# Head-by-head expert selection for the first token block, with the expert gathers started as soon as the first indices are known

A Trainium2 kernel in Tile, reviewed for correctness before it was run.

## The reference

~~~python
import jax, jax.numpy as jnp
from jax import lax
import numpy as np
D_MODEL = 1024
BATCH = 1
SEQ = 1024
DEPTH = 1
PLE_DIM = 256
SB_HEADS = 8
SB_HEAD_DIM = 64
SB_WIDTH = SB_HEADS * SB_HEAD_DIM
SB_BLOCK = 128
ML_HEADS = 4
ML_HEAD_DIM = 128
ML_WIDTH = ML_HEADS * ML_HEAD_DIM
ML_CHUNK = 128
CONV_WIDTH = 4
PEER_HEADS = 8
PEER_KEYS = 128
PEER_EXPERTS = PEER_KEYS * PEER_KEYS
PEER_QDIM = 256
PEER_HALF = PEER_QDIM // 2
PEER_TOPK = 16
PEER_BLOCK = 128
ALPHA = (2.0 * DEPTH) ** 0.25
BETA = (8.0 * DEPTH) ** -0.25
LN_EPS = 1e-5
IN_SIZES = (SB_WIDTH, SB_WIDTH, SB_WIDTH, ML_WIDTH, ML_WIDTH, ML_WIDTH, ML_WIDTH, ML_HEADS, ML_HEADS, D_MODEL, D_MODEL)
IN_WIDTH = sum(IN_SIZES)
kernel_name = 'hybrid_stickbreak_mlstm_peer_deepnorm'
def layer_norm(x, g, b):
    xf = x.astype(jnp.float32)
    mu = jnp.mean(xf, axis=-1, keepdims=True)
    var = jnp.mean(jnp.square(xf - mu), axis=-1, keepdims=True)
    return ((xf - mu) * lax.rsqrt(var + LN_EPS) * g + b).astype(x.dtype)
def split_heads(t, n_heads):
    b, s, _ = t.shape
    return t.reshape(b, s, n_heads, -1).transpose(0, 2, 1, 3)
def merge_heads(t):
    b, h, s, d = t.shape
    return t.transpose(0, 2, 1, 3).reshape(b, s, h * d)
def causal_conv(x, w, b):
    k_w = w.shape[0]
    s = x.shape[1]
    xp = jnp.pad(x, ((0, 0), (k_w - 1, 0), (0, 0)))
    y = b
    for j in range(k_w):
        y = y + w[j] * xp[:, k_w - 1 - j:k_w - 1 - j + s]
    return y
def stick_breaking_attention(q, k, v):
    s_len, dh = q.shape[2], q.shape[3]
    scale = dh ** -0.5
    outs = []
    for blk in range(s_len // SB_BLOCK):
        t0 = blk * SB_BLOCK
        kl = t0 + SB_BLOCK
        z = jnp.einsum('bhtd,bhsd->bhts', q[:, :, t0:kl], k[:, :, :kl]).astype(jnp.float32) * scale
        t_idx = t0 + jnp.arange(SB_BLOCK)[:, None]
        s_idx = jnp.arange(kl)[None, :]
        causal = s_idx < t_idx
        log_beta = jax.nn.log_sigmoid(z)
        log_one_minus = jnp.where(causal, jax.nn.log_sigmoid(-z), 0.0)
        tail = lax.cumsum(log_one_minus, axis=3, reverse=True) - log_one_minus
        w = jnp.where(causal, jnp.exp(log_beta + tail), 0.0)
        outs.append(jnp.einsum('bhts,bhsd->bhtd', w.astype(v.dtype), v[:, :, :kl]))
    return jnp.concatenate(outs, axis=2)
def mlstm_chunkwise(q, k, v, log_i, log_f):
    b_, h_, s_len, d = q.shape
    L = ML_CHUNK
    nc = s_len // L
    f32 = jnp.float32
    q = q.astype(f32).reshape(b_, h_, nc, L, d)
    k = (k.astype(f32) * d ** -0.5).reshape(b_, h_, nc, L, d)
    v = v.astype(f32).reshape(b_, h_, nc, L, d)
    li = log_i.reshape(b_, h_, nc, L)
    bcum = jnp.cumsum(log_f.reshape(b_, h_, nc, L), axis=-1)
    b_last = bcum[..., -1]
    w_end = b_last[..., None] - bcum + li
    m_loc = jnp.max(w_end, axis=-1)
    e_end = jnp.exp(w_end - m_loc[..., None])
    c_loc = jnp.einsum('bhcsd,bhcse->bhcde', e_end[..., None] * v, k)
    n_loc = jnp.einsum('bhcs,bhcse->bhce', e_end, k)
    def step(carry, inp):
        c_st, n_st, m_st = carry
        cl, nl, ml, bl = inp
        m_new = jnp.maximum(bl + m_st, ml)
        a = jnp.exp(bl + m_st - m_new)
        g = jnp.exp(ml - m_new)
        c_new = a[..., None, None] * c_st + g[..., None, None] * cl
        n_new = a[..., None] * n_st + g[..., None] * nl
        return (c_new, n_new, m_new), (c_st, n_st, m_st)
    init = (jnp.zeros((b_, h_, d, d), f32), jnp.zeros((b_, h_, d), f32), jnp.zeros((b_, h_), f32))
    xs = (jnp.moveaxis(c_loc, 2, 0), jnp.moveaxis(n_loc, 2, 0), jnp.moveaxis(m_loc, 2, 0), jnp.moveaxis(b_last, 2, 0))
    _, (c_prev, n_prev, m_prev) = lax.scan(step, init, xs)
    c_prev = jnp.moveaxis(c_prev, 0, 2)
    n_prev = jnp.moveaxis(n_prev, 0, 2)
    m_prev = jnp.moveaxis(m_prev, 0, 2)
    d_log = bcum[..., :, None] - bcum[..., None, :] + li[..., None, :]
    tri = jnp.tril(jnp.ones((L, L), dtype=bool))
    d_log = jnp.where(tri, d_log, -jnp.inf)
    inter_log = bcum + m_prev[..., None]
    m_t = jnp.maximum(inter_log, jnp.max(d_log, axis=-1))
    a_t = jnp.exp(inter_log - m_t)
    s_w = jnp.einsum('bhctd,bhcsd->bhcts', q, k) * jnp.exp(d_log - m_t[..., None])
    num = a_t[..., None] * jnp.einsum('bhcde,bhcte->bhctd', c_prev, q) + jnp.einsum('bhcts,bhcsd->bhctd', s_w, v)
    den = a_t * jnp.einsum('bhce,bhcte->bhct', n_prev, q) + jnp.sum(s_w, axis=-1)
    h = num / jnp.maximum(jnp.abs(den), jnp.exp(-m_t))[..., None]
    return h.reshape(b_, h_, s_len, d)
def token_mixer(h, w_in, b_igate, b_fgate, conv_w, conv_b, w_branch_sb, w_branch_ml, w_out):
    proj = h @ w_in
    offs = []
    acc = 0
    for sz in IN_SIZES[:-1]:
        acc += sz
        offs.append(acc)
    sb_q, sb_k, sb_v, ml_q, ml_k, ml_v, ml_o, ml_i, ml_f, gate_sb, gate_ml = jnp.split(proj, offs, axis=-1)
    o_sb = merge_heads(stick_breaking_attention(split_heads(sb_q, SB_HEADS), split_heads(sb_k, SB_HEADS), split_heads(sb_v, SB_HEADS)))
    qk = jax.nn.silu(causal_conv(jnp.concatenate([ml_q, ml_k], axis=-1), conv_w, conv_b))
    ml_q, ml_k = jnp.split(qk, 2, axis=-1)
    log_i = (ml_i + b_igate).astype(jnp.float32).transpose(0, 2, 1)
    log_f = jax.nn.log_sigmoid((ml_f + b_fgate).astype(jnp.float32)).transpose(0, 2, 1)
    h_ml = mlstm_chunkwise(split_heads(ml_q, ML_HEADS), split_heads(ml_k, ML_HEADS), split_heads(ml_v, ML_HEADS), log_i, log_f)
    o_ml = jax.nn.sigmoid(ml_o) * merge_heads(h_ml).astype(h.dtype)
    y = jax.nn.sigmoid(gate_sb) * (o_sb @ w_branch_sb) + jax.nn.sigmoid(gate_ml) * (o_ml @ w_branch_ml)
    return y @ w_out
def peer_ffn(h, wq, k1, k2, u_tab, v_tab):
    b_, s_len, d = h.shape
    q = (h @ wq).astype(jnp.float32).reshape(b_, s_len, PEER_HEADS, 2, PEER_HALF)
    s1 = jnp.einsum('bshd,nd->bshn', q[..., 0, :], k1.astype(jnp.float32))
    s2 = jnp.einsum('bshd,nd->bshn', q[..., 1, :], k2.astype(jnp.float32))
    v1, i1 = lax.top_k(s1, PEER_TOPK)
    v2, i2 = lax.top_k(s2, PEER_TOPK)
    cand = (v1[..., :, None] + v2[..., None, :]).reshape(b_, s_len, PEER_HEADS, PEER_TOPK * PEER_TOPK)
    cidx = (i1[..., :, None] * PEER_KEYS + i2[..., None, :]).reshape(b_, s_len, PEER_HEADS, PEER_TOPK * PEER_TOPK)
    top_s, pos = lax.top_k(cand, PEER_TOPK)
    idx = jnp.take_along_axis(cidx, pos, axis=-1)
    gates = jax.nn.softmax(top_s, axis=-1).astype(h.dtype)
    nb = s_len // PEER_BLOCK
    def blockify(t):
        return jnp.moveaxis(t.reshape((b_, nb, PEER_BLOCK) + t.shape[2:]), 1, 0)
    def expert_block(args):
        hb, ib, gb = args
        ue = jnp.take(u_tab, ib, axis=0)
        act = jax.nn.gelu(jnp.einsum('btd,bthkd->bthk', hb, ue), approximate=False)
        ve = jnp.take(v_tab, ib, axis=0)
        return jnp.einsum('bthk,bthkd->btd', gb * act, ve)
    out = lax.map(expert_block, (blockify(h), blockify(idx), blockify(gates)))
    return jnp.moveaxis(out, 0, 1).reshape(b_, s_len, d)
def setup_inputs(seed: int = 0) -> dict:
    key = jax.random.key(seed)
    ks = jax.random.split(key, 24)
    f32 = jnp.float32
    nrm = lambda k, shape, s: jax.random.normal(k, shape, f32) * s
    dn = DEPTH
    b_f = jnp.broadcast_to(jnp.linspace(3.0, 6.0, ML_HEADS, dtype=f32), (dn, ML_HEADS)) + nrm(ks[5], (dn, ML_HEADS), 0.01)
    return {
        'x': nrm(ks[0], (BATCH, SEQ, D_MODEL), 1.0),
        'p': nrm(ks[1], (DEPTH, BATCH, SEQ, PLE_DIM), 1.0),
        'ln0_g': 1.0 + nrm(ks[2], (D_MODEL,), 0.01),
        'ln0_b': nrm(ks[3], (D_MODEL,), 0.01),
        'w_in': nrm(ks[4], (dn, D_MODEL, IN_WIDTH), D_MODEL ** -0.5),
        'b_igate': nrm(ks[6], (dn, ML_HEADS), 0.1),
        'b_fgate': b_f,
        'conv_w': nrm(ks[7], (dn, CONV_WIDTH, 2 * ML_WIDTH), CONV_WIDTH ** -0.5),
        'conv_b': nrm(ks[8], (dn, 2 * ML_WIDTH), 0.01),
        'w_branch_sb': nrm(ks[9], (dn, SB_WIDTH, D_MODEL), BETA * SB_WIDTH ** -0.5),
        'w_branch_ml': nrm(ks[10], (dn, ML_WIDTH, D_MODEL), BETA * ML_WIDTH ** -0.5),
        'w_out': nrm(ks[11], (dn, D_MODEL, D_MODEL), BETA * D_MODEL ** -0.5),
        'ln1_g': 1.0 + nrm(ks[12], (dn, D_MODEL), 0.01),
        'ln1_b': nrm(ks[13], (dn, D_MODEL), 0.01),
        'peer_wq': nrm(ks[14], (dn, D_MODEL, PEER_HEADS * PEER_QDIM), D_MODEL ** -0.5),
        'peer_k1': nrm(ks[15], (dn, PEER_KEYS, PEER_HALF), PEER_HALF ** -0.5),
        'peer_k2': nrm(ks[16], (dn, PEER_KEYS, PEER_HALF), PEER_HALF ** -0.5),
        'peer_u': nrm(ks[17], (dn, PEER_EXPERTS, D_MODEL), D_MODEL ** -0.5),
        'peer_v': nrm(ks[18], (dn, PEER_EXPERTS, D_MODEL), BETA * PEER_HEADS ** -0.5),
        'w_ple_gate': nrm(ks[19], (dn, D_MODEL, D_MODEL), D_MODEL ** -0.5),
        'w_ple': nrm(ks[20], (dn, PLE_DIM, D_MODEL), PLE_DIM ** -0.5),
        'ln2_g': 1.0 + nrm(ks[21], (dn, D_MODEL), 0.01),
        'ln2_b': nrm(ks[22], (dn, D_MODEL), 0.01),
    }
def reference(x, p, ln0_g, ln0_b, w_in, b_igate, b_fgate, conv_w, conv_b, w_branch_sb, w_branch_ml, w_out, ln1_g, ln1_b, peer_wq, peer_k1, peer_k2, peer_u, peer_v, w_ple_gate, w_ple, ln2_g, ln2_b):
    h = layer_norm(x, ln0_g, ln0_b)
    for i in range(DEPTH):
        mix = token_mixer(h, w_in[i], b_igate[i], b_fgate[i], conv_w[i], conv_b[i], w_branch_sb[i], w_branch_ml[i], w_out[i])
        h = layer_norm(ALPHA * h + mix, ln1_g[i], ln1_b[i])
        ffn = peer_ffn(h, peer_wq[i], peer_k1[i], peer_k2[i], peer_u[i], peer_v[i])
        ple = jax.nn.sigmoid(h @ w_ple_gate[i]) * (p[i] @ w_ple[i])
        h = layer_norm(ALPHA * h + ffn + ple, ln2_g[i], ln2_b[i])
    return h
_first_inputs = setup_inputs
def setup_inputs(seed=0):
    import zlib
    import numpy as np
    out = dict(_first_inputs(seed))
    spreads = {}
    factors = {'ln0_g': 17.97,
     'ln0_b': 19.489,
     'b_igate': 200.0,
     'b_fgate': 3.303,
     'conv_w': 65.822,
     'conv_b': 200.0,
     'ln1_g': 64.355,
     'ln1_b': 60.958,
     'ln2_g': 165.886,
     'ln2_b': 170.67,
     'w_ple_gate': 3.327}
    for name, (base, spread) in spreads.items():
        noise = np.random.default_rng([zlib.crc32(name.encode()), seed]).standard_normal(out[name].shape)
        drawn = base * np.exp(spread * noise) if base else spread * noise
        out[name] = __import__('jax').numpy.asarray(drawn.astype(out[name].dtype))
    for name, factor in factors.items():
        out[name] = (out[name] * factor).astype(out[name].dtype)
    return out
_drawn_inputs = setup_inputs
def setup_inputs(seed=0):
    import zlib
    import numpy as np
    out = dict(_drawn_inputs(seed))
    spreads = {}
    factors = {'p': 6.481,
     'conv_b': 8.0,
     'w_ple_gate': 8.0,
     'w_ple': 6.495,
     'ln2_g': 5.494,
     'ln2_b': 5.493}
    for name, (base, spread) in spreads.items():
        noise = np.random.default_rng([zlib.crc32(name.encode()), seed]).standard_normal(out[name].shape)
        drawn = base * np.exp(spread * noise) if base else spread * noise
        out[name] = __import__('jax').numpy.asarray(drawn.astype(out[name].dtype))
    for name, factor in factors.items():
        out[name] = (out[name] * factor).astype(out[name].dtype)
    return out
~~~

## The kernel before

This version passed the check below.

Parts that the change does not touch are left out, as marked.

~~~python
import math
from contextlib import ExitStack
from itertools import chain
import concourse.bass as bass
import concourse.tile as tile
from concourse import mybir
from concourse._compat import with_exitstack
from concourse.masks import make_identity
F32 = mybir.dt.float32
F32R = mybir.dt.float32r
U32 = mybir.dt.uint32
U16 = mybir.dt.uint16
AF = mybir.ActivationFunctionType
OP = mybir.AluOpType
AX = mybir.AxisListType
D = 1024
S = 1024
P = 128
NTB = S // P
NH = 8
NM = 4
NE = 16384
ALPHA = 2.0 ** 0.25
LN_EPS = 1e-5
NEG = -(2.0 ** 100)
LOW = -3.0e38
ROW_US = 1.15
CD = 20
ED = 1
K = 6
ORDER = [(0, 1), (2, 3, 4)]
# ... lines 32 to 34 left out
NCS = 7
RANKS = [(0, 0, 1, 16), (16, 1, 2, 8), (24, 2, 3, 5), (29, 3, 4, 4), (33, 4, 5, 3), (36, 5, 8, 2), (42, 8, 16, 1)]
NC50 = 50
STEP = 32768.0
def _classes():
    r, to = [], 0
    for lo in range(0, 16, 4):
        blocks = []
        for a0 in range(lo + 4):
            b0, b1 = lo // (a0 + 1), (lo + 4) // (a0 + 1)
            if b0 == b1:
                continue
            of, first, _, nb = [x for x in RANKS if x[1] <= a0 < x[2]][0]
            if blocks and blocks[-1][3] == a0 and blocks[-1][4:6] == (b0, b1) and blocks[-1][6] == (nb, first):
                blocks[-1] = blocks[-1][:3] + (a0 + 1,) + blocks[-1][4:]
            else:
                blocks.append((to, of + (a0 - first) * nb + b0, a0, a0 + 1, b0, b1, (nb, first)))
            to += b1 - b0
        r.append((blocks, to))
    return r
CLASSES = _classes()
BLOCKS = [(0, 1), (2, 3, 4), (5, 6, 7)]
DENSE = (7, 3, 4)
DCOL = 256
NPRE = 8
OFF = (0, 256, 0)
HOTS = "DAAD"
RATES = {"mix": 1.0, "branch": 1.0, "keys": 1.0, "choose": 1.0, "last": 1.0, "dense": 1.0}
FAST = {0}
FASTQ = {0}
SLOTS = 5
W = 384
TABLES = {AF.Exp: "natural_log_exp_and_others", AF.Ln: "natural_log_exp_and_others",
          AF.Sigmoid: "sigmoid_and_others", AF.Gelu: "gelu_and_others"}
class Merge:
    def __init__(self, *gens):
        self.live = [[0.0, i, g] for i, g in enumerate(gens)]
    def __iter__(self):
        now = 0.0
        while self.live:
            e = min(self.live, key=lambda x: x[:2])
            try:
                e[0] += next(e[2])
            except StopIteration:
                self.live.remove(e)
                continue
            t = min(x[0] for x in self.live)
            yield max(0.0, t - now)
            now = max(now, t)
class Stream:
    def __init__(self, load, split, ahead):
        self.items, self.load, self.split, self.ahead = [], load, split, ahead
        self.n, self.raw, self.out = 0, [], []
    def get(self, ap):
        assert self.items[self.n][0] is ap
        while len(self.out) < len(self.items) and len(self.out) <= self.n + 1:
            while len(self.raw) < len(self.items) and len(self.raw) <= self.n + self.ahead:
                self.raw.append(self.load(self.items[len(self.raw)][0]))
            i = len(self.out)
            self.out.append(self.split(self.raw[i]) if self.items[i][1] else [self.raw[i]])
        self.n += 1
        return self.out[self.n - 1]
@with_exitstack
def body(ctx: ExitStack, tc: tile.TileContext, a, out):
    nc = tc.nc
    sb = ctx.enter_context(tc.tile_pool(name="sb", bufs=1))
    ps = ctx.enter_context(tc.tile_pool(name="ps", bufs=1, space=bass.MemoryType.PSUM))
    dr = ctx.enter_context(tc.tile_pool(name="dr", bufs=1, space=bass.MemoryType.DRAM))
    vec, pe, pool, dma = nc.vector, nc.tensor, nc.gpsimd, nc.sync
    def order(after, before, kind=mybir.DependencyClass.NoSync):
        tc.add_manual_dep(after.ins, before.ins.name,
                          mybir.DependencyInfo(kind, mybir.DependencyReason.DATA), reason="order")
    class Chain:
        def __init__(self, depth):
            self.depth, self.past, self.gate = depth, [], None
        def __getattr__(self, op):
            def f(*args, **kw):
                x = getattr(vec, op)(*args, **kw)
                if self.gate:
                    order(x, self.gate, mybir.DependencyClass.Sync)
                self.past.append(x)
                if len(self.past) > self.depth:
                    order(x, self.past.pop(0), mybir.DependencyClass.Sync)
                return x
            return f
    class Act:
        table = load = None
        used = []
        def activation(self, o, i, f, **kw):
            want = TABLES.get(f)
            if want and want != self.table:
                self.load, self.table = nc.scalar.preload_act_table_set(want), want
                for x in self.used:
# ... lines 128 to 130 left out
            if want:
                order(x, self.load)
                self.used.append(x)
        def loose(self, o, i, f):
            x = nc.scalar.activation(o, i, f)
            if self.table not in (None, TABLES[f]):
                order(nc.scalar.preload_act_table_set(self.table), x)
        def copy(self, o, i):
            nc.scalar.activation(o, i, AF.Copy)
    act = Act()
    def T(shape, dt, tag, bufs=1):
        return sb.tile(shape, dt, name=tag, tag=tag, bufs=bufs)
    def PT(tag, shape=(P, 512)):
        return ps.tile(list(shape), F32, name=tag, tag=tag, bufs={"g": 4, "z": 2, "m": 2}[tag])
    def c6(name, shape=(P, 4, W), dt=F32):
        return sb.tile(list(shape), dt, name=name, tag="c6", bufs=8)
    def c4(name, shape=(P, D)):
        return sb.tile(list(shape), F32, name=name, tag="c4", bufs=NC4)
    def r4(name):
        return sb.tile([P, D], F32, name=name, tag="r4", bufs=NR4)
    def c2(name, shape=(P, 512), dt=F32):
        return sb.tile(list(shape), dt, name=name, tag="c2", bufs=NC2)
    def csel(name, shape=(P, 512)):
        return sb.tile(list(shape), F32, name=name, tag="cs", bufs=NCS)
    first = [c4("xt") for _ in BLOCKS[0]]
    for j, xt in enumerate(first):
        dma.dma_start(xt, a["x"][j * P:(j + 1) * P, :])
    ident = T([P, P], F32, "ident")
# ... lines 159 to 182 left out
    vec.tensor_copy(maskm, tmp[:, :P])
    posn = T([P, NC50], F32, "posn")
    for blocks, _ in CLASSES:
        for to, src, a0, a1, b0, b1, (nb, _) in blocks:
            pool.iota(posn[:, to:to + (a1 - a0) * (b1 - b0)], pattern=[[nb, a1 - a0], [1, b1 - b0]], base=src,
                      channel_multiplier=0, allow_small_or_imprecise_dtypes=True)
    vec.tensor_scalar(posn, posn, STEP, None, op0=OP.mult)
    iota128 = T([P, P], F32, "iota128")
    pool.iota(iota128, pattern=[[1, P]], base=0, channel_multiplier=0, allow_small_or_imprecise_dtypes=True)
# ... lines 192 to 204 left out
    dma.dma_start(k12, a["k12"])
    def split(src, hi, lo):
        act.activation(hi, src, AF.Copy)
        vec.tensor_tensor(lo, src, hi, op=OP.subtract)
    def load_piece(ap):
        wf = T([P] + list(ap.shape[1:]), F32, "wf", 8)
        dma.dma_start(wf, ap)
        return wf
    def split_piece(wf):
        if wf.shape[1] == 2:
            hl = [T([P, 2, 512], F32R, "wf", 8) for _ in range(2)]
            split(wf, *hl)
            return hl
        halves = []
        for i in range(2):
            halves.append([c2("hl", (P, 4, P), F32R) for _ in range(2)])
            split(wf[:, 4 * i:4 * i + 4, :], *halves[i])
        return halves
    stream = Stream(load_piece, split_piece, 4)
    def mm(o, l, r, first, last):
        if len(l) == 1:
            pe.matmul(o, l[0], r[0], start=first, stop=last)
        else:
            pe.matmul(o, l[0], r[0], start=first, stop=False)
            pe.matmul(o, l[0], r[1], start=False, stop=False)
            pe.matmul(o, l[1], r[0], start=False, stop=last)
    class Plain:
        def __init__(self, *ts):
            self.ts = ts
        def put(self, q, c, src, gb):
            for k in range(4):
                act.activation(self.ts[q][:, k, c], src[:, k, :], AF.Identity, scale=gb[:, 0, 4 * q + k, None],
# ... lines 237 to 239 left out
    class Halves:
        def __init__(self):
            self.hl = [[T([P, 4, 2 * P], F32R, "vr", K) for _ in range(2)] for _ in range(2)]
        def put(self, q, c, src, gb):
            split(src, self.hl[0][q][:, :, c], self.hl[1][q][:, :, c])
        def __call__(self, pc):
# ... lines 246 to 337 left out
    h0d = dr.tile([S, D], F32, name="h0d")
    h1d = dr.tile([S, D], F32, name="h1d")
    kTd = dr.tile([4, P, S], F32, name="kTd")
    vSd = dr.tile([4, P, NTB, P], F32, name="vSd")
    based = dr.tile([S, D], F32, name="based")
    ND = len(DENSE)
    Gd = dr.tile([ND, 8, 2, P, 64, 16], F32, name="Gd")
# ... lines 345 to 400 left out
    def project(o):
# ... lines 402 to 415 left out
        F = slice(32, 32 + NM)
# ... lines 417 to 426 left out
        vec.memset(o.vx[:, :, :, 128:129], 1.0)
        def stored(dst, n):
            def f(m, p_):
                t = c2("stored")[:, :n]
# ... lines 431 to 466 left out
    def attention(o):
# ... lines 468 to 538 left out
        N = len(work)
# ... lines 540 to 548 left out
    def mlstm(o):
        li, lf, (mq, mk), vx = o.g[0:NM], o.g[32:32 + NM], o.cqk, o.vx
        for j in range(o.n):
            tsl = slice(j * P, (j + 1) * P)
            mo = o.mo[j]
            R = csel("mR", (P, 4, P))
            bcum, M, nM = (R[0:NM, i, :] for i in (1, 2, 3))
            R = R[0:68, 0, :]
            vec.memset(R, 0.0)
            G = R[0:NM, :]
# ... lines 559 to 564 left out
            dg = T([NM, NM], F32, "mdg", 1)
            vec.tensor_tensor(mprev, nM[:, P - 1:P], mprev, op=OP.add)
            vec.tensor_scalar(dg, ident[:NM, :NM], mprev, None, op0=OP.mult)
            vec.tensor_tensor(mprev, bcum[:, P - 1:P], M[:, P - 1:P], op=OP.add)
            pS = PT("m")
            for h in range(NM):
# ... lines 571 to 579 left out
            ae = T([P, 3, NM], F32, "mae", 2)
            act.activation(ae[:, 2, :], pc[:, 128:128 + NM], AF.Exp)
            act.activation(ae[:, 0, :], col[:, 32:36], AF.Exp)
            vec.tensor_scalar(ae[:, 1, :], col[:, 64:68], 88.7, None, op0=OP.min)
            act.activation(ae[:, 1, :], ae[:, 1, :], AF.Exp)
            yield 2.0
            pE = PT("m")
            for h in range(NM):
                pe.matmul(pE[:, h * P:(h + 1) * P], identr, maskm, start=True, stop=False)
                pe.matmul(pE[:, h * P:(h + 1) * P], ident[:NM, h:h + 1].to_broadcast([NM, P]), nM,
                          start=False, stop=True)
            E = c2("mE", (P, NM, P))
            for h in range(NM):
                act.activation(E[:, h, :], pE[:, h * P:(h + 1) * P], AF.Exp, bias=col[:, h:h + 1])
            vec.tensor_tensor(sw, E, sw, op=OP.mult)
            yield 3.0
# ... lines 596 to 599 left out
            vec.tensor_tensor(kn, pK.rearrange("p (h e) -> p h e", h=NM),
                              E[:, :, P - 1:P].to_broadcast([P, NM, P]), op=OP.mult)
            yield 2.0
            nd = T([P, NM, 129], F32, "mnd", 1)
            for hp in range(2):
# ... lines 605 to 613 left out
                for e in range(2):
                    h = 2 * hp + e
                    pe.matmul(p2[:, e, :], sw[:, h, :], vx[:, j, h, :], start=True, stop=True)
                vec.tensor_tensor(nd[:, 2 * hp:2 * hp + 2, :], nd[:, 2 * hp:2 * hp + 2, :], p2, op=OP.add)
                yield 1.0
                pC = PT("m", (P, 2, 129))
# ... lines 620 to 622 left out
                for e in range(2):
                    h = 2 * hp + e
                    vec.scalar_tensor_tensor(Cst[h], Cst[h], ae[:, 2, h:h + 1], pC[:, e, :],
                                             op0=OP.mult, op1=OP.add)
                yield 1.0
            dn = T([P, NM], F32, "mdn", 2)
            act.activation(dn, nd[:, :, 128], AF.Abs)
            vec.tensor_tensor(dn, dn, ae[:, 1, :], op=OP.max)
            vec.reciprocal(dn, dn)
            om = csel("mom", (P, NM, P))
            for h in range(NM):
                vec.scalar_tensor_tensor(om[:, h, :], nd[:, h, 0:128], dn[:, h:h + 1],
# ... lines 635 to 641 left out
    def back(acc, hT, n, u, by, alone=False):
        for k in range(4):
            pe.matmul(acc[:, k * P:(k + 1) * P], hT(2 * u + k // 2)[0][:, k % 2, n * P:(n + 1) * P], by,
                      start=alone, stop=alone, skip_group_check=not alone)
    def gates(o):
        o.yT = [c6("yT")[:, :, :o.w] for _ in range(2)]
        for u in range(2):
            yield from gemm(o.q["gate"][u], o.hT, range(4), lambda m, p_: act.copy(o.yT[u][:, m, :], p_[:, :o.w]),
                            False, o.w)
    def branch(o):
        w = o.w
        yT = o.yT
        for u in range(2):
            act.activation(yT[u], yT[u], AF.Sigmoid)
        for br, src in enumerate((o.os, o.cqk[0])):
            for u in range(2):
                gt = [None] * 4
                def gate(m, p_):
                    gt[m] = c2("gt_")[:, :w]
                    act.activation(gt[m], p_[:, :w], AF.Sigmoid)
                def mix(m, p_):
                    yt = yT[u][:, m, :]
                    if br == 0:
                        vec.tensor_tensor(yt, p_[:, :w], yt, op=OP.mult)
                    else:
                        vec.tensor_tensor(gt[m], p_[:, :w], gt[m], op=OP.mult)
                        vec.tensor_tensor(yt, yt, gt[m], op=OP.add)
                if br == 1:
                    yield from gemm(o.q["gate"][2 + u], o.hT, range(4), gate, False, w)
                yield from gemm(o.q["mix"][2 * br + u], Plain(src[:, :, :w]), range(4), mix, False, w)
        mx = [c4("mx") for _ in range(o.n)]
        if o.i in FAST:
            for j in range(o.n):
                dma.dma_start(mx[j], h0d[o.t0 + j * P:o.t0 + (j + 1) * P, :])
        if o.i in FASTQ:
            gb = load_ln(1)
            o.h1 = Halves()
        wo = [[stream.get(p)[0] for p in o.q["out"][u]] for u in range(2)]
        for n in range(o.n):
            st = T([P, 8], F32, "ns", 2)
            for u in range(2):
                acc = PT("g")
                for k in range(8):
                    pe.matmul(acc, yT[k // 4][:, k % 4, n * P:(n + 1) * P], wo[u][k // 2][:, k % 2, :],
                              start=k == 0, stop=k == 7)
                    if k == 0 and o.i not in FAST:
                        back(acc, o.hT, n, u, alf)
                c = slice(u * 512, (u + 1) * 512)
                if o.i in FAST:
                    vec.scalar_tensor_tensor(mx[n][:, c], mx[n][:, c], ALPHA, acc, op0=OP.mult, op1=OP.add)
                else:
                    act.activation(mx[n][:, c], acc, AF.Copy, accum_out=st[:, u:u + 1])
                yield 7.0
            if o.i in FASTQ:
                for _ in layer_norm([mx[n]], *gb):
                    dma.dma_start(h1d[o.t0 + n * P:o.t0 + (n + 1) * P, :], mx[n])
            else:
                standard(mx[n], st)
            transpose_to(mx[n], o.h1, n, lnT[:, 1])
            yield 1.0
    def best(v, s, VI, head, half):
        V, I = (t[:, half, head, :] for t in VI)
# ... lines 704 to 707 left out
        v.max_index(I[:, 8:16], V[:, 8:16], s)
    def keys(o):
        w = o.w
        r1 = o.h1
        o.hold = [c6("hold", (P, 8, P)) for _ in range(2)] if o.i == 0 and o.n == 2 else None
        o.VI = [(T([P, 2, NH, 16], F32, "V", 3), T([P, 2, NH, 16], U16, "I", 3)) for _ in range(o.n)]
        def ev_q(u):
            def f(m, p_):
                hh = u * 4 + m
                head, half = hh // 2, hh % 2
                q = c2("pq")[:, :w]
                act.activation(q, p_[:, :w], AF.Copy)
                psc = PT("m")
                for j in range(o.n):
                    pe.matmul(psc[:, j * P:(j + 1) * P], q[:, j * P:(j + 1) * P], k12[:, half, :],
                              start=True, stop=True)
                sc = c2("sc", (P, 4, P))
                n = 1 if o.hold else o.n
                act.activation(sc[:, :n], psc[:, :n * P].rearrange("p (j n) -> p j n", j=n), AF.Copy)
                for j in range(n):
                    best(vec, sc[:, j, :], o.VI[j], head, half)
                if o.hold:
                    act.copy(o.hold[hh // 8][:, hh % 8, :], psc[:, P:2 * P])
            return f
        for u in range(4):
            yield from gemm(o.q["q"][u], r1, range(4), ev_q(u), False, w)
    def embed(o):
        r1 = o.h1
        pTf = c4("pTf", (P, 2, 512))[:, :, :o.w]
        dma.dma_start(pTf, a["pT"][:, :, o.t0:o.t0 + o.w])
        for u in range(2):
            c = slice(u * 512, (u + 1) * 512)
            gs = [c2("gs") for _ in range(o.n)]
            yield from gemm(o.q["ple"][u][0], r1, range(o.n),
                            lambda n, p_: act.activation(gs[n], p_, AF.Sigmoid), True, 512)
            def ev_p(n, p_):
                r = slice(o.t0 + n * P, o.t0 + (n + 1) * P)
                vec.tensor_tensor(gs[n], gs[n], p_, op=OP.mult)
                if o.i in FASTQ:
                    h = c2("h1p")
                    dma.dma_start(h, h1d[r, c])
                    vec.scalar_tensor_tensor(gs[n], h, ALPHA, gs[n], op0=OP.mult, op1=OP.add)
                else:
                    h = PT("m")
                    back(h, r1, n, u, ident, True)
                    vec.scalar_tensor_tensor(gs[n], h, ALPHA, gs[n], op0=OP.mult, op1=OP.add)
                    if o.tbs[n] not in DENSE:
                        h1 = c2("h1p")
                        act.copy(h1, h)
                        dma.dma_start(h1d[r, c], h1)
                dma.dma_start(based[r, c], gs[n])
                if u == 1:
                    ex.add(o.tbs[n])
            yield from gemm(o.q["ple"][u][1], lambda pc: [pTf], range(o.n), ev_p, True, 512)
    chosen = {}
    cvec, evec = Chain(CD), Chain(ED)
    def choose(o, tbs):
        for tb in tbs:
            j = tb - o.tbs[0]
            V, I = o.VI[j]
            if o.hold and j == 1:
                for hh in range(2 * NH):
                    best(cvec, o.hold[hh // 8][:, hh % 8, :], o.VI[j], hh // 2, hh % 2)
                    yield 1.0
                cvec.gate = None
            t4 = csel("top", (P, 4, P))
            fI = t4[:, 0:2, :].rearrange("p a (h k) -> p a h k", h=NH)
            ts = t4[:, 2, :].rearrange("p (h k) -> p h k", h=NH)
            fp = t4[:, 3, :].rearrange("p (h k) -> p h k", h=NH)
            cvec.tensor_copy(fI, I)
            cvec.tensor_scalar(fI[:, 0], fI[:, 0], 128.0, None, op0=OP.mult)
            cv = csel("cv", (P, NH, NC50))
            ci = csel("ci", (P, NH, NC50))
            def sums(dst, src, of, a0, a1, b0, b1):
                na, nb = a1 - a0, b1 - b0
                d = dst[:, :, of:of + na * nb]
                l, r = src[:, 0, :, a0:a1], src[:, 1, :, b0:b1]
                if na == 1:
                    l = l.to_broadcast([P, NH, nb])
                elif nb == 1:
                    r = r.to_broadcast([P, NH, na])
                else:
                    d = d.rearrange("p h (a b) -> p h a b", b=nb)
                    l = l[:, :, :, None].to_broadcast([P, NH, na, nb])
                    r = r[:, :, None, :].to_broadcast([P, NH, na, nb])
                cvec.tensor_tensor(d, l, r, op=OP.add)
            for of, a0, a1, nb in RANKS:
                sums(cv, V, of, a0, a1, 0, nb)
            yield 2.0
            pos = T([P, NH, 16], U32, "pos", 1)
            for h in range(NH):
                c = cv[:, h, :]
                cvec.max(ts[:, h, 0:8], c)
                cvec.max_index(pos[:, h, 0:8], ts[:, h, 0:8], c)
                cvec.match_replace(c, ts[:, h, 0:8], c, LOW)
                cvec.max(ts[:, h, 8:16], c)
                cvec.max_index(pos[:, h, 8:16], ts[:, h, 8:16], c)
                if h % 4 == 3:
                    yield 2.5
            cvec.tensor_copy(fp, pos)
            cvec.tensor_scalar(fp, fp, STEP, None, op0=OP.mult)
            idf = T([P, NH, 16], F32, "idf", 1)
            for blocks, _ in CLASSES:
                for to, _, *ab, _ in blocks:
                    sums(ci, fI, to, *ab)
            cvec.tensor_tensor(ci, ci, posn[:, None, :].to_broadcast([P, NH, NC50]), op=OP.add)
            yield 2.5
            for i, (_, n) in enumerate(CLASSES):
                k = slice(4 * i, 4 * i + 4)
                step = NH if n * 4 * NH <= D else NH // 2
                for h in range(0, NH, step):
                    h = slice(h, h + step)
                    shape = [P, step, 4, n]
                    eq = c4("eq")[:, :step * 4 * n].rearrange("p (h k n) -> p h k n", h=step, k=4)
                    cvec.tensor_tensor(eq, ci[:, h, None, :n].to_broadcast(shape),
                                       fp[:, h, k, None].to_broadcast(shape), op=OP.subtract)
                    cvec.tensor_reduce(idf[:, h, k], eq, axis=AX.X, op=OP.min, apply_absolute_value=True)
                    yield 2 * (step * 4 * n + 60) * 1.05e-3
            vidx = T([P, P], U32, "vidx", 5)
            x = cvec.tensor_copy(vidx, idf.rearrange("p h k -> p (h k)"))
            gt = T([P, NH, 16], F32, "gt", 5)
            cvec.tensor_tensor(gt, ts, ts[:, :, 0:1].to_broadcast([P, NH, 16]), op=OP.subtract)
            act.loose(gt, gt, AF.Exp)
            sm = T([P, NH], F32, "sm", 1)
            cvec.tensor_reduce(sm, gt, axis=AX.X, op=OP.add)
            cvec.reciprocal(sm, sm)
            cvec.tensor_tensor(gt, gt, sm[:, :, None].to_broadcast([P, NH, 16]), op=OP.mult)
            if tb in DENSE:
                yield from spread(tb, vidx, gt)
            else:
                chosen[tb] = vidx, gt
                cvec.gate = x if o.hold and j == 0 else None
                ex.add(tb)
                yield 1.0
    def spread(tb, vidx, gt):
        d = DENSE.index(tb)
        sel = T([P, 4, P], F32, "sel", 1)
        f = csel("self", (P, 2, P))
        ii = csel("seli", (P, 2, P)).bitcast(U32)
        vec.tensor_scalar(ii[:, 0], vidx, 7, None, op0=OP.logical_shift_right)
        vec.tensor_scalar(ii[:, 1], vidx, 127, None, op0=OP.bitwise_and)
        vec.tensor_copy(f, ii)
        by = HOTS
        pt = PT("z", (P, 4, P))
        pe.transpose(pt[:, 0], f[:, 0], ident)
        pe.transpose(pt[:, 1], f[:, 1], ident)
        pe.transpose(pt[:, 2], gt.rearrange("p h k -> p (h k)"), ident)
        act.copy(sel[:, 0:3], pt[:, 0:3])
        if "A" in by:
            act.activation(sel[:, 3], pt[:, 2], AF.Copy, scale=-1.0)
        yield 2.0
        for q in range(8):
            st = [c4("stage", (P, 64, 16)) for _ in range(2)]
            for t in range(q * 16, q * 16 + 16, 4):
                A, B = (csel(n, (P, 4, P)) for n in ("ohA", "ohB"))
                pg = PT("z", (P, 4, P))
                vec.tensor_tensor(A, iota128[:, None, :].to_broadcast([P, 4, P]),
                                  sel[:, 0, t:t + 4, None].to_broadcast([P, 4, P]), op=OP.is_equal)
                for k in range(4):
                    i2, gate, minus = (sel[:, i, t + k:t + k + 1] for i in (1, 2, 3))
                    if by[k] == "A":
                        act.activation(B[:, k], iota128, AF.Abs, bias=i2, scale=-1.0)
                        act.activation(B[:, k], B[:, k], AF.Relu, bias=gate, scale=minus)
                    else:
                        vec.tensor_scalar(B[:, k], iota128, i2, gate, op0=OP.is_equal, op1=OP.mult)
                for k in range(4):
                    pe.matmul(pg[:, k], B[:, k], A[:, k], start=True, stop=True)
# ... lines 875 to 878 left out
            for i in range(2):
                dma.dma_start(Gd[d, q, i], st[i])
    def slot(tb):
        o = [o for o in blks if tb in o.tbs][0]
        j = tb - o.tbs[0]
        return o.h1T[:, :, j * P:(j + 1) * P]
    def halve():
        r = [[c6("h1s", dt=F32R) for _ in range(2)] for _ in range(2)]
        for q in range(2):
            for d, tb in enumerate(DENSE):
                c = slice(d * P, (d + 1) * P)
                split(slot(tb)[:, 4 * q:4 * q + 4, :], *[t[:, :, c] for t in r[q]])
        return r
    def ahead(ys):
        h = h1Ts[:, :, DCOL:DCOL + ND * P]
        for e in range(NPRE):
            if e % 4 == 0:
                y = c6("yp") if e == 0 else T([P, 4, 387], F32, "vx", 1)[:, :, :W]
            wu = stream.get(experts[e][0])[0]
            pu = PT("m")
            for k in range(8):
                pe.matmul(pu[:, :W], wu[:, k, :], h[:, k, :], start=k == 0, stop=k == 7)
            ys.append(y[:, e % 4, :])
            act.activation(ys[e], pu[:, :W], AF.Gelu)
            yield 5.2
    def dense(h1s, ys):
        w = ND * P
        acc = [[PT("g"), PT("g")], [PT("g"), PT("g")], [PT("z"), PT("z")]]
        gp = [[None, None], [None, None]]
        todo = []
        def back(e, y, wv):
            for d in range(ND):
                for c in range(2):
                    pe.matmul(acc[d][c], y[:, d * P:(d + 1) * P], wv[:, c * 512:(c + 1) * 512],
                              start=e == 0, stop=e == P - 1)
        def load(e, cs=(0, 1)):
            if e < P:
                i, k = divmod(e, 64)
                src = Gd[:, :, i, :, k:k + 8, :].rearrange("d q p i t -> p (d q) i t")
                for c in cs:
                    gp[e // 8 % 2][c] = c6("gp", (P, 4 * ND, 8, 16))
                    dma.dma_start(gp[e // 8 % 2][c], src[:, 4 * ND * c:4 * ND * (c + 1)])
        def score(e):
            wu = stream.get(experts[e][0])
            pu = PT("m")
            for k in range(8):
                i, j = divmod(k, 4)
                mm(pu[:, :w], [t[:, j, :] for t in wu[i]], [t[:, j, :] for t in h1s[i]], k == 0, k == 7)
            y = csel("y")[:, :w]
            act.activation(y, pu[:, :w], AF.Gelu)
            return y
        load(0)
        for e in range(P):
# ... lines 932 to 935 left out
            elif e % 8 == 0:
                load(e + 8)
            y = score(e) if e >= NPRE else ys[e]
            wv = stream.get(experts[e][1])[0]
            y3 = y.rearrange("p (c a t) -> p c a t", c=2, t=16)
            for c in range(2):
                vec.tensor_tensor(y3[:, c], y3[:, c], gp[e // 8 % 2][c][:, :, e % 8, :], op=OP.mult)
            todo.append((e, y, wv))
            if len(todo) > 1:
                back(*todo.pop(0))
            yield 9.2 if e >= NPRE else 5.2
        back(*todo.pop(0))
        g, b = ln2
        hs = []
        for d, tb in enumerate(DENSE):
            h = c4("accd")
            dma.dma_start(h, based[tb * P:(tb + 1) * P, :])
            for c in range(2):
                cs = slice(c * 512, (c + 1) * 512)
                vec.tensor_tensor(h[:, cs], h[:, cs], acc[d][c], op=OP.add)
            hs.append(h)
        for d in layer_norm(hs, g, b):
            dma.dma_start(out[DENSE[d] * P:(DENSE[d] + 1) * P, :], hs[d])
            yield 1.0
    class Experts:
        def __init__(self):
            self.todo, self.ready, self.gens = [], [], []
            self.e = self.v = None
            self.fifo = []
            self.rate = 1.0
            self.half = []
        def add(self, tb):
            self.half.append(tb)
            if self.half.count(tb) == 2:
                self.todo.append(tb)
        def row(self, idx, s, use):
            vr = T([P, D], F32, "vr", K)
            pool.indirect_dma_start(out=vr, out_offset=None, in_=use[0],
                                    in_offset=bass.IndirectOffsetOnAxis(ap=idx[:, s:s + 1], axis=0))
            self.fifo.append((vr, use[1]))
            while len(self.fifo) >= K:
                self.pop()
        def pop(self):
            vr, f = self.fifo.pop(0)
            f(vr)
        def flush(self):
            while self.fifo:
                self.pop()
        def first(self, tb):
            vidx, gt = chosen[tb]
            w = T([P, P], F32, "w", 2)
            h = r4("h1r")
            dma.dma_start(h, h1d[tb * P:(tb + 1) * P, :])
            for s in range(P):
                self.row(vidx, s, (a["u"], lambda vr, s=s: evec.scalar_tensor_tensor(
                    vr, vr, 1.0, h, op0=OP.mult, op1=OP.mult, accum_out=w[:, s:s + 1])))
                yield ROW_US
            self.flush()
            self.ready.append((tb, w, vidx, gt))
        def second(self, tb, w, vidx, gt):
            act.loose(w, w, AF.Gelu)
            vec.tensor_tensor(w, w, gt.rearrange("p h k -> p (h k)"), op=OP.mult)
            acc = r4("acc")
            dma.dma_start(acc, based[tb * P:(tb + 1) * P, :])
            for s in range(P):
                self.row(vidx, s, (a["v"], lambda vr, s=s: evec.scalar_tensor_tensor(
                    acc, vr, w[:, s:s + 1], acc, op0=OP.mult, op1=OP.add)))
                yield ROW_US
            self.flush()
            g, b = ln2
            for _ in layer_norm([acc], g, b):
                dma.dma_start(out[tb * P:(tb + 1) * P, :], acc)
            yield 1.0
        def step(self):
            if self.e is None and self.todo and len(self.ready) < 1:
                self.e = self.first(self.todo.pop(0))
            if self.v is None and self.ready:
                self.v = self.second(*self.ready.pop(0))
            t = None
            for k in "ev":
                g = getattr(self, k)
                if g is not None:
                    try:
                        t = (t or 0.0) + next(g)
                    except StopIteration:
                        setattr(self, k, None)
                        t = t or 0.0
            return t
    ex = Experts()
    ln2 = []
    def main():
        yield from pre(blks[0])
        ln2.extend(load_ln(2))
        for i, o in enumerate(blks):
            if i == 0:
                yield from project(o)
            ex.rate = RATES["mix"]
            yield from Merge(attention(o), chain(recurrent(o), Merge(mlstm(o), gates(o))))
            ex.rate = RATES["branch"]
            yield from branch(o)
            ex.rate = RATES["keys"]
            if i + 1 < len(blks):
                nxt = blks[i + 1]
                yield from Merge(keys(o), pre(nxt))
                ex.rate = RATES["choose"]
                yield from Merge(choose(o, ORDER[i]), chain(embed(o), project(nxt)))
            else:
                h1s = halve()
                yield from keys(o)
                ex.rate = RATES["last"]
                ys = []
                yield from Merge(choose(o, [t for t in o.tbs if t in DENSE]), chain(embed(o), ahead(ys)))
                ex.rate = RATES["dense"]
                yield from Merge(choose(o, [t for t in o.tbs if t not in DENSE]), dense(h1s, ys))
    now = bg = 0.0
    for c in main():
        now += c * ex.rate
        while bg < now:
            t = ex.step()
            if t is None:
                bg = now
                break
            bg += t
    while ex.step() is not None:
        pass
def _pieces(w):
    k, n = w.shape
    return w.reshape(k // 256, 2, P, n // 512, 512).transpose(3, 0, 2, 1, 4)
def layout(i):
# ... lines 1065 to 1091 left out
def _row(v):
    return v if v.ndim == 1 else v[0]
def _np_stack(parts):
    import numpy as np
    return np.stack(parts, axis=1)
def kernel(**inputs):
    import numpy as np
    import concourse.bacc as bacc
    from concourse.bass_utils import run_bass_kernel_spmd
    nc = bacc.Bacc("TRN2", target_bir_lowering=False, num_devices=1, dynamic_dma_scratch_size=2048)
    arrays, aps = {}, {}
    for name, v in layout({k: np.asarray(v) for k, v in inputs.items()}).items():
        v = np.ascontiguousarray(v)
        arrays[f"in_{name}_dram"] = v
        aps[name] = nc.dram_tensor(f"in_{name}_dram", v.shape, mybir.dt.from_np(v.dtype), kind="ExternalInput").ap()
    out = nc.dram_tensor("out_0_dram", (S, D), F32, kind="ExternalOutput").ap()
# ... lines 1108 to 1112 left out
~~~

## The change

The change starts the PEER expert gathers of token block 0 earlier. The selection code moves out of `choose` into a generator `pick` that works on ranges of heads, and `keys` runs it after query groups 0, 1 and 3 on the heads just scored. `Experts.known` publishes how many index columns are ready, and `first` waits at that limit. `second` still waits until `embed` has stored the `based` rows.

~~~diff
--- before.py
+++ after.py
@@ -62,8 +62,9 @@
 RATES = {"mix": 1.0, "branch": 1.0, "keys": 1.0, "choose": 1.0, "last": 1.0, "dense": 1.0}
 FAST = {0}
 FASTQ = {0}
 SLOTS = 5
+PARTS = {0: (0, 2), 1: (2, 4), 3: (4, 8)}
 W = 384
 TABLES = {AF.Exp: "natural_log_exp_and_others", AF.Ln: "natural_log_exp_and_others",
           AF.Sigmoid: "sigmoid_and_others", AF.Gelu: "gelu_and_others"}
 class Merge:
@@ -728,10 +729,16 @@
                     best(vec, sc[:, j, :], o.VI[j], head, half)
                 if o.hold:
                     act.copy(o.hold[hh // 8][:, hh % 8, :], psc[:, P:2 * P])
             return f
+        o.pick = pick(o, o.tbs[0], PARTS.values()) if o.hold else None
         for u in range(4):
             yield from gemm(o.q["q"][u], r1, range(4), ev_q(u), False, w)
+            if o.hold and u in PARTS:
+                for c in o.pick:
+                    if c is None:
+                        break
+                    yield c
     def embed(o):
         r1 = o.h1
         pTf = c4("pTf", (P, 2, 512))[:, :, :o.w]
         dma.dma_start(pTf, a["pT"][:, :, o.t0:o.t0 + o.w])
@@ -763,83 +770,96 @@
     cvec, evec = Chain(CD), Chain(ED)
     def choose(o, tbs):
         for tb in tbs:
             j = tb - o.tbs[0]
-            V, I = o.VI[j]
             if o.hold and j == 1:
                 for hh in range(2 * NH):
                     best(cvec, o.hold[hh // 8][:, hh % 8, :], o.VI[j], hh // 2, hh % 2)
                     yield 1.0
                 cvec.gate = None
-            t4 = csel("top", (P, 4, P))
-            fI = t4[:, 0:2, :].rearrange("p a (h k) -> p a h k", h=NH)
-            ts = t4[:, 2, :].rearrange("p (h k) -> p h k", h=NH)
-            fp = t4[:, 3, :].rearrange("p (h k) -> p h k", h=NH)
-            cvec.tensor_copy(fI, I)
-            cvec.tensor_scalar(fI[:, 0], fI[:, 0], 128.0, None, op0=OP.mult)
-            cv = csel("cv", (P, NH, NC50))
-            ci = csel("ci", (P, NH, NC50))
+            if o.hold and j == 0:
+                yield from o.pick
+            else:
+                yield from (c for c in pick(o, tb, [(0, NH)]) if c is not None)
+    def pick(o, tb, parts):
+        j = tb - o.tbs[0]
+        V, I = o.VI[j]
+        t4 = csel("top", (P, 4, P))
+        fI = t4[:, 0:2, :].rearrange("p a (h k) -> p a h k", h=NH)
+        ts = t4[:, 2, :].rearrange("p (h k) -> p h k", h=NH)
+        fp = t4[:, 3, :].rearrange("p (h k) -> p h k", h=NH)
+        cv = csel("cv", (P, NH, NC50))
+        ci = csel("ci", (P, NH, NC50))
+        pos = T([P, NH, 16], U32, "pos", 1)
+        idf = T([P, NH, 16], F32, "idf", 1)
+        vidx = T([P, P], U32, "vidx", 5)
+        gt = T([P, NH, 16], F32, "gt", 5)
+        for h0, h1 in parts:
+            n = h1 - h0
+            hs = slice(h0, h1)
             def sums(dst, src, of, a0, a1, b0, b1):
                 na, nb = a1 - a0, b1 - b0
-                d = dst[:, :, of:of + na * nb]
-                l, r = src[:, 0, :, a0:a1], src[:, 1, :, b0:b1]
+                d = dst[:, hs, of:of + na * nb]
+                l, r = src[:, 0, hs, a0:a1], src[:, 1, hs, b0:b1]
                 if na == 1:
-                    l = l.to_broadcast([P, NH, nb])
+                    l = l.to_broadcast([P, n, nb])
                 elif nb == 1:
-                    r = r.to_broadcast([P, NH, na])
+                    r = r.to_broadcast([P, n, na])
                 else:
                     d = d.rearrange("p h (a b) -> p h a b", b=nb)
-                    l = l[:, :, :, None].to_broadcast([P, NH, na, nb])
-                    r = r[:, :, None, :].to_broadcast([P, NH, na, nb])
+                    l = l[:, :, :, None].to_broadcast([P, n, na, nb])
+                    r = r[:, :, None, :].to_broadcast([P, n, na, nb])
                 cvec.tensor_tensor(d, l, r, op=OP.add)
+            cvec.tensor_copy(fI[:, :, hs], I[:, :, hs])
+            cvec.tensor_scalar(fI[:, 0, hs], fI[:, 0, hs], 128.0, None, op0=OP.mult)
             for of, a0, a1, nb in RANKS:
                 sums(cv, V, of, a0, a1, 0, nb)
-            yield 2.0
-            pos = T([P, NH, 16], U32, "pos", 1)
-            for h in range(NH):
+            yield 0.25 * n
+            for h in range(h0, h1):
                 c = cv[:, h, :]
                 cvec.max(ts[:, h, 0:8], c)
                 cvec.max_index(pos[:, h, 0:8], ts[:, h, 0:8], c)
                 cvec.match_replace(c, ts[:, h, 0:8], c, LOW)
                 cvec.max(ts[:, h, 8:16], c)
                 cvec.max_index(pos[:, h, 8:16], ts[:, h, 8:16], c)
                 if h % 4 == 3:
                     yield 2.5
-            cvec.tensor_copy(fp, pos)
-            cvec.tensor_scalar(fp, fp, STEP, None, op0=OP.mult)
-            idf = T([P, NH, 16], F32, "idf", 1)
+            cvec.tensor_copy(fp[:, hs], pos[:, hs])
+            cvec.tensor_scalar(fp[:, hs], fp[:, hs], STEP, None, op0=OP.mult)
             for blocks, _ in CLASSES:
                 for to, _, *ab, _ in blocks:
                     sums(ci, fI, to, *ab)
-            cvec.tensor_tensor(ci, ci, posn[:, None, :].to_broadcast([P, NH, NC50]), op=OP.add)
-            yield 2.5
-            for i, (_, n) in enumerate(CLASSES):
+            cvec.tensor_tensor(ci[:, hs], ci[:, hs], posn[:, None, :].to_broadcast([P, n, NC50]), op=OP.add)
+            yield 0.3 * n
+            for i, (_, m) in enumerate(CLASSES):
                 k = slice(4 * i, 4 * i + 4)
-                step = NH if n * 4 * NH <= D else NH // 2
-                for h in range(0, NH, step):
+                step = n if m * 4 * n <= D else n // 2
+                for h in range(h0, h1, step):
                     h = slice(h, h + step)
-                    shape = [P, step, 4, n]
-                    eq = c4("eq")[:, :step * 4 * n].rearrange("p (h k n) -> p h k n", h=step, k=4)
-                    cvec.tensor_tensor(eq, ci[:, h, None, :n].to_broadcast(shape),
+                    shape = [P, step, 4, m]
+                    eq = c4("eq")[:, :step * 4 * m].rearrange("p (h k n) -> p h k n", h=step, k=4)
+                    cvec.tensor_tensor(eq, ci[:, h, None, :m].to_broadcast(shape),
                                        fp[:, h, k, None].to_broadcast(shape), op=OP.subtract)
                     cvec.tensor_reduce(idf[:, h, k], eq, axis=AX.X, op=OP.min, apply_absolute_value=True)
-                    yield 2 * (step * 4 * n + 60) * 1.05e-3
-            vidx = T([P, P], U32, "vidx", 5)
-            x = cvec.tensor_copy(vidx, idf.rearrange("p h k -> p (h k)"))
-            gt = T([P, NH, 16], F32, "gt", 5)
-            cvec.tensor_tensor(gt, ts, ts[:, :, 0:1].to_broadcast([P, NH, 16]), op=OP.subtract)
-            act.loose(gt, gt, AF.Exp)
-            sm = T([P, NH], F32, "sm", 1)
-            cvec.tensor_reduce(sm, gt, axis=AX.X, op=OP.add)
-            cvec.reciprocal(sm, sm)
-            cvec.tensor_tensor(gt, gt, sm[:, :, None].to_broadcast([P, NH, 16]), op=OP.mult)
-            if tb in DENSE:
-                yield from spread(tb, vidx, gt)
-            else:
+                    yield 2 * (step * 4 * m + 60) * 1.05e-3
+            cs = slice(h0 * 16, h1 * 16)
+            x = cvec.tensor_copy(vidx[:, cs], idf[:, hs].rearrange("p h k -> p (h k)"))
+            if tb not in DENSE:
                 chosen[tb] = vidx, gt
-                cvec.gate = x if o.hold and j == 0 else None
-                ex.add(tb)
-                yield 1.0
+                ex.known(tb, h1 * 16)
+            if h1 < NH:
+                yield None
+        cvec.tensor_tensor(gt, ts, ts[:, :, 0:1].to_broadcast([P, NH, 16]), op=OP.subtract)
+        act.loose(gt, gt, AF.Exp)
+        sm = T([P, NH], F32, "sm", 1)
+        cvec.tensor_reduce(sm, gt, axis=AX.X, op=OP.add)
+        cvec.reciprocal(sm, sm)
+        cvec.tensor_tensor(gt, gt, sm[:, :, None].to_broadcast([P, NH, 16]), op=OP.mult)
+        if tb in DENSE:
+            yield from spread(tb, vidx, gt)
+        else:
+            cvec.gate = x if o.hold and j == 0 else None
+            yield 1.0
     def spread(tb, vidx, gt):
         d = DENSE.index(tb)
         sel = T([P, 4, P], F32, "sel", 1)
         f = csel("self", (P, 2, P))
@@ -962,13 +982,15 @@
             self.todo, self.ready, self.gens = [], [], []
             self.e = self.v = None
             self.fifo = []
             self.rate = 1.0
-            self.half = []
+            self.n, self.stored = {}, set()
+        def known(self, tb, n):
+            if tb not in self.n:
+                self.todo.append(tb)
+            self.n[tb] = n
         def add(self, tb):
-            self.half.append(tb)
-            if self.half.count(tb) == 2:
-                self.todo.append(tb)
+            self.stored.add(tb)
         def row(self, idx, s, use):
             vr = T([P, D], F32, "vr", K)
             pool.indirect_dma_start(out=vr, out_offset=None, in_=use[0],
                                     in_offset=bass.IndirectOffsetOnAxis(ap=idx[:, s:s + 1], axis=0))
@@ -986,8 +1008,10 @@
             w = T([P, P], F32, "w", 2)
             h = r4("h1r")
             dma.dma_start(h, h1d[tb * P:(tb + 1) * P, :])
             for s in range(P):
+                while s >= self.n[tb]:
+                    yield ROW_US
                 self.row(vidx, s, (a["u"], lambda vr, s=s: evec.scalar_tensor_tensor(
                     vr, vr, 1.0, h, op0=OP.mult, op1=OP.mult, accum_out=w[:, s:s + 1])))
                 yield ROW_US
             self.flush()
@@ -1008,9 +1032,9 @@
             yield 1.0
         def step(self):
             if self.e is None and self.todo and len(self.ready) < 1:
                 self.e = self.first(self.todo.pop(0))
-            if self.v is None and self.ready:
+            if self.v is None and self.ready and self.ready[0][0] in self.stored:
                 self.v = self.second(*self.ready.pop(0))
             t = None
             for k in "ev":
                 g = getattr(self, k)
~~~

## The check

The check is the build for the chip, then a run in the instruction-level simulator with its race detector on. The run must end, and the outputs must be finite and agree with the reference within bounds. The ways it can end:

A. it passes
B. a data race: two accesses to the same memory (SBUF, PSUM or DRAM) that nothing orders, a PSUM bank conflict among them
C. a semaphore race: a wait that different increments can meet, or an increment or clear that is not ordered with a wait and can change what the wait sees
D. deadlock or hang: instructions wait on each other for ever, whether the build finds the cycle, the simulator stops, or the run times out
E. NaN or inf turns up in an output or on the way
F. wrong values: finite, but they differ from the reference by more than the check allows
G. a read of memory that was never written or still holds another tile's data, or an access out of bounds
H. the build refuses the kernel: no space, an operand or instruction that the hardware rules do not allow, or a check of the builder such as low-precision accumulation
I. the chip stops the program with an error

## The review, before the run

**Part boundaries.** `hh = u * 4 + m; head, half = hh // 2, hh % 2` finishes two heads per `u`. `PARTS = {0: (0, 2), 1: (2, 4), 3: (4, 8)}` therefore asks only for scored heads. `o.pick` survives the `break` because `o` holds it. The last part has no `None`, so it runs to its end inside `keys`, and `yield from o.pick` in `choose` then does nothing. `cvec.gate = x` is still set before block 1's deferred `best` calls.

**Shapes.** The class widths are cumulative: 8, 20, 35, 50. With n = 2, 4 and 8 heads, `step*4*m` is at most 400, 800 and 800, under the 1024 columns of `eq`. The rank blocks and the class blocks each fill all 50 columns of `cv` and `ci` for every head of a part. `vidx[:, cs]` uses columns 0:32, 32:64 and 64:128, which matches `h1 * 16`. Gathers in flight read other columns than the later writes.

**Slots.** `top`, `cv` and `ci` hold three of seven `cs` slots during `keys`; nothing visible there takes more. `Halves` keeps four of the six `vr` slots until the last gate matmuls of `embed(0)`, so early rows have two slots. The consumer of row 0 is traced after row 5, but it needs only row 0's gather and can be scheduled ahead, so this slows rather than blocks. `eq` now shares `c4` with `pre(nxt)`; `NC4` and `pre` are not shown, which leaves a small deadlock risk.

**`based`.** `second` needs `self.ready[0][0] in self.stored`, and `embed` adds the block after its `u == 1` store is traced. This is safe. The wait `while s >= self.n[tb]` also ends, because every index becomes known.

**`h1d`, the place of least trust.** The old `add` needed two calls, one from `choose` and one from `embed`. `first` could not be traced until both were done. Now `known` alone puts the block on `todo`, and `first` at once issues `dma.dma_start(h, h1d[tb * P:(tb + 1) * P, :])`.
- For blocks 0 and 1 this is safe: block group 0 is in `FASTQ`, so `branch` stored those `h1d` rows before `keys`.
- For blocks 5 and 6 it is safe: `embed` completes in the Merge before their `choose`.
- For block 2 it is not. Group 1 is outside `FASTQ`, and its only `h1d` store is `dma.dma_start(h1d[r, c], h1)` in `embed`. That runs in `Merge(choose(o, ORDER[i]), chain(embed(o), project(nxt)))`, beside the `choose` that calls `known(2, 128)`.

Costs inside that Merge: `pick` yields 2.0 + 5.0 + 2.4 + about 8.3, so `known` comes at about 17.7. `embed` first runs three gate tiles of eight 512-column matmuls, near 7 each by the similar loop in `branch`. Its first `h1d` store comes at about 22 and the second half at about 48. `known` precedes both.

The remaining question is whether `ex.e` is free.
- `first(0)` takes 128 × 1.15 ≈ 147, and `first(1)` beside `second(0)` about 295, so `e` is empty near 442 after its start.
- The main line up to this point holds the rest of `keys(0)` (~50), `embed(0)` and `project(1)` (~100), attention with `recurrent`, mLSTM and gates (~146), `branch(1)` (~128), `keys(1)` (~83) and 18 more. That is at least about 510.
- `ready` is empty too, because `second(1)` has already popped it.

So `first(2)` is most likely traced before the stores. Tile derives dependencies from trace order, so it sees a read followed by writes. It makes the writes wait, and no race is reported. The rows were never written, so `h1r` receives NaN fill. The products with `h` make `w` NaN, then Gelu, `acc`, and output rows 256–383.

The cause is a read of unwritten DRAM. The symptom should be NaN, unless the tool names the read itself. A longer expert backlog than estimated would hide the fault.

Chances: A 0.17, B 0.03, C 0.01, D 0.06, E 0.40, F 0.03, G 0.28, H 0.02, I 0.00.

Forecast: E

## The result

The version produced NaN or inf.

~~~text
NonfiniteError: h1d_153 has 131072 nan elements, 100%
~~~

## The repair

A later version passed the same check. Against the failing version:

~~~diff
--- before.py
+++ after.py
@@ -1025,19 +1025,20 @@
                 self.row(vidx, s, (a["v"], lambda vr, s=s: evec.scalar_tensor_tensor(
                     acc, vr, w[:, s:s + 1], acc, op0=OP.mult, op1=OP.add)))
                 yield ROW_US
             self.flush()
             g, b = ln2
             for _ in layer_norm([acc], g, b):
                 dma.dma_start(out[tb * P:(tb + 1) * P, :], acc)
             yield 1.0
         def step(self):
-            if self.e is None and self.todo and len(self.ready) < 1:
+            if self.e is None and self.todo and len(self.ready) < 1 and (
+                    self.todo[0] in BLOCKS[0] or self.todo[0] in self.stored):
                 self.e = self.first(self.todo.pop(0))
             if self.v is None and self.ready and self.ready[0][0] in self.stored:
                 self.v = self.second(*self.ready.pop(0))
             t = None
             for k in "ev":
                 g = getattr(self, k)
                 if g is not None:
                     try:
                         t = (t or 0.0) + next(g)
~~~

## Why

**The fault.** The change splits one starting condition into two and leaves one read without its guard.

Before, `add` put a block on `todo` only when `self.half.count(tb) == 2`: one call from `choose`, one from `embed`. `first` therefore could not be traced until `embed` had traced its stores for that block.

After, `known` alone does `self.todo.append(tb)`, and `add` only records `self.stored.add(tb)`. The new test `self.ready[0][0] in self.stored` guards `second`, which reads `based`. No such test guards `first`, whose opening read is `dma.dma_start(h, h1d[tb * P:(tb + 1) * P, :])`.

**Which block.**
- Blocks 0 and 1 belong to group 0, which is in `FASTQ`. `branch` stores their `h1d` rows before `keys` runs.
- Blocks 3, 4 and 7 are in `DENSE`, so `known` is never called for them.
- Blocks 5 and 6 are chosen in the last Merge, after `embed` has ended.
- Block 2 remains. Its only visible `h1d` store is `dma.dma_start(h1d[r, c], h1)` in `embed`, which runs in the same Merge as the `choose` that calls `known`.

**Order of events.** By the yields, `known(2, 128)` comes after 2.0 + 5.0 + 2.4 + 8.35, about 17.7. `embed` must first run its `ple` gate matmuls over three tiles. The review puts its first store of block 2 near 22, an estimate because `gemm` is left out.

Once `e` is free and `ready` is empty, the next `step` traces `first(2)` and its load of `h1d`. The stores are traced later. Dependencies follow trace order, so this is a read followed by writes: the writes wait for the read, and no race is reported. The simulator fills unwritten memory with NaN, and the load meets it.

**The message fits.** `131072` is 128 × 1024, one block of full rows, while `h1d` has eight times as many. The other visible read of `h1d`, `dma.dma_start(h, h1d[r, c])` in `embed`, covers 128 × 512 = 65536. So the read is the one in `first`. `100%` shows that neither half was there. Had the load been traced between the `u == 0` and `u == 1` stores, it would have waited for that half, and about 50% would have been NaN.

**The repair.** It is one condition on starting `first`: `self.todo[0] in BLOCKS[0] or self.todo[0] in self.stored`. In `ev_p` the call `ex.add(o.tbs[n])` comes at `u == 1`, after both halves of `h1d` have been traced. For block 2 the load now follows the stores in trace order, and Tile makes it wait for them. That cures the fault.

The term `in BLOCKS[0]` keeps the early start for blocks 0 and 1. It holds because `FASTQ = {0}` covers the same group; if group 0 left `FASTQ`, that term would have to go too. When the condition refuses, `step` returns `None` if `second` is idle too, and `main` carries on, so nothing hangs. No other line differs, so the split into parts, the slots and the wait on `self.n[tb]` stay as they were, and the passing version contains them.

**Not settled.** The message names neither block nor instruction; block 2 follows from the code. The exact moment of `first(2)` rests on cost estimates. The run stopped at the `h1d` data, so how far the NaN would have travelled is not run.

## On a chip

It would do harm on a chip: the load is ordered before the stores, so block 2's scores would be computed from whatever bytes that DRAM held, and output rows 256–383 would be wrong unless those bytes happened to be the right rows. This rests on the code and its trace order; what unwritten DRAM holds on a chip is not shown.

## The review in hindsight

The review named the cause, the block and the letter. The deciding step was to ask what the old double count had protected: "The old `add` needed two calls, one from `choose` and one from `embed`." It then listed the producer of `h1d` for each block group and found that block 2's store lies in a generator merged with the `choose` that releases it.

It also checked whether `ex.e` and `ready` would be free at that moment, which turned a possible early read into a likely one. The order 17.7 before about 22 agrees with the reported `100%`, since a load traced between the two stores would have found half of each row.

One detail differed. It followed the NaN through `w`, Gelu and `acc` to the output, while the tool stopped at the `h1d` data; it had allowed for that with "unless the tool names the read itself".

## What to carry to other kernels

When a change splits a joint ready condition into separate ones, list every buffer the released code reads and name, for each, the condition that now covers its writer. Here `based` got a new guard and `h1d` got none. Do this for each path that writes the buffer: the same `h1d` was filled early for one block group and late for another. Tile orders accesses as they are traced, so a read traced before its write is ordered ahead of it, raises no race and fetches whatever the memory held before, here bytes never written.
